# A change to a kernel

A Trainium2 kernel in raw Bass. Each change is traced through the code before it is run; then its result is given, and at the end why.

## The inputs

From the reference program:

~~~python
D_MODEL = 1024
BATCH = 1
SEQ = 512
DEPTH = 1
MIX_WIDTH = D_MODEL
NSA_WIDTH = MIX_WIDTH // 2
NSA_HEAD_DIM = 64
NSA_HEADS = NSA_WIDTH // NSA_HEAD_DIM
NSA_KV_HEADS = 2
NSA_GROUP = NSA_HEADS // NSA_KV_HEADS
NSA_KV_WIDTH = NSA_KV_HEADS * NSA_HEAD_DIM
CMP_STRIDE = 16
CMP_BLOCK = 2 * CMP_STRIDE
CMP_HIDDEN = 4 * NSA_HEAD_DIM
SEL_BLOCK = 64
N_SELECT = 16
WINDOW = 512
Q_BLOCK = 128
FORCED_SCORE = 1.0e4
MLSTM_WIDTH = MIX_WIDTH - NSA_WIDTH
MLSTM_HEADS = 4
MLSTM_V_DIM = MLSTM_WIDTH // MLSTM_HEADS
MLSTM_QK_DIM = MLSTM_V_DIM // 2
MLSTM_QK_WIDTH = MLSTM_HEADS * MLSTM_QK_DIM
MLSTM_CHUNK = 64
CONV_WIDTH = 4
REL_BUCKETS = 32
REL_MAX_DISTANCE = 128
MEM_TOKENS = 256
XATTN_HEADS = 4
XATTN_HEAD_DIM = D_MODEL // XATTN_HEADS
D_FF = -(-8 * D_MODEL // (3 * 256)) * 256
NORM_EPS = 1e-6
NEG_INF = -1.0e30
IN_WIDTH = sum(IN_SIZES)
IN_OFFSETS = tuple(int(o) for o in np.cumsum(IN_SIZES)[:-1])
DEPTH_2 = 2
N_A = DEPTH_2 // 2
N_B = DEPTH_2 - N_A
N_HEADS = 16
def setup_inputs(seed=0):
    out = dict(first_inputs(seed))
    for name, value in second_inputs(seed + 1).items():
        if name != "x":
            out[name + "_2"] = value
    return out
def setup_inputs(seed=0):
    import zlib
    import numpy as np
    out = dict(_drawn_inputs(seed))
    spreads = {}
    factors = {'cmp_pos_k': 8.0,
     'cmp_pos_v': 6.615,
     'conv_b': 5.522,
     'mlstm_norm': 3.57,
     'mix_norm_post': 3.404,
     'xattn_norm_pre': 4.263,
     'mem_norm': 2.747,
     'xattn_norm_post': 4.194,
     'ffn_norm_pre': 3.757,
     'ffn_norm_post': 5.925,
     'ffn1_norm_2': 8.0,
     'mix_norm_2': 8.0,
     'ffn2_norm_2': 8.0,
     'conv_b_pw1_2': 59.51,
     'conv_b_dw_2': 53.205,
     'conv_ln_g_2': 45.592,
     'conv_ln_b_2': 64.0,
     'conv_b_pw2_2': 61.584,
     'kv_norm_2': 26.468,
     'final_norm_2': 8.698}
    for name, (base, spread) in spreads.items():
        noise = np.random.default_rng([zlib.crc32(name.encode()), seed]).standard_normal(out[name].shape)
        drawn = base * np.exp(spread * noise) if base else spread * noise
        out[name] = __import__('jax').numpy.asarray(drawn.astype(out[name].dtype))
    for name, factor in factors.items():
        out[name] = (out[name] * factor).astype(out[name].dtype)
    return out
~~~

## The kernel

This version passes the check below. Parts that the changes do not touch are left out, as marked.

~~~python
import concourse.bass as bass
import numpy as np
from concourse import mybir
from contextlib import ExitStack
P = 128
D, S, MEM, DFF = 1024, 512, 256, 2816
HALF = 256
KC = D // P
FC = DFF // P
TB = S // P
DH = 64
NCMP = S // 16 - 1
# ... lines 13 to 27 left out
STAGES = [("in", 24, 24), ("cmp", 8, 0), ("out", 8, 8), ("xkv", 16, 16), ("xq", 8, 8), ("xo", 8, 8),
          ("gu0", 44, 44), ("dn0", 24, 8), ("gu1", 44, 44), ("dn1", 24, 8), ("pw1", 16, 16),
          ("pw2", 8, 8), ("gu2", 44, 44), ("dn2", 24, 8), ("kv", 16, 16), ("gu3", 44, 44),
          ("dn3", 24, 8), ("q", 8, 8), ("o", 8, 8), ("gu4", 44, 44), ("dn4", 24, 8)]
OPERANDS = [("mix", 8), ("cmp", 2), ("nsa", 4), ("ml", 4), ("mem", 8), ("xq", 8), ("xo", 8),
            ("gu0", 16), ("gu1", 16), ("pw1", 8), ("pw2", 8), ("gu2", 8), ("kv", 8), ("gu3", 8),
            ("q", 8), ("o", 8), ("gu4", 8)]
WHOLE = {"post_x": 4, "post_ffn": 7}
NORMS = [("mix", 8, 9, 1), ("mem", 8, 9, 1), ("post_mix", 8, 9, 1), ("xq", 8, 9, 1), ("post_x", 12, 13, 2), ("gu0", 0, 0, 2),
         ("post_ffn", 9, 10, 2), ("gu1", 0, 0, 2), ("pw1", 8, 9, 1), ("ln_mean", 0, 0, 1), ("ln_var", 8, 9, 1), ("gu2", 8, 9, 1),
         ("kv", 8, 9, 1), ("q", 8, 9, 1), ("gu4", 8, 9, 1), ("final", 8, 9, 1)]
X_PAIRS = {"post_x": 0, "post_ffn": 8}
VECTORS = [("mix_norm_pre", 8), ("mix_norm_post", 8), ("xattn_norm_pre", 8), ("mem_norm", 8),
           ("xattn_norm_post", 8), ("ffn_norm_pre", 8), ("ffn_norm_post", 8), ("ffn1_0", 8),
# ... lines 42 to 58 left out
ACTED0, _ = starts([("gu0", FC), ("gu1", FC), ("pw1", KC), ("gu2", FC), ("gu3", FC), ("gu4", FC)])
# ... lines 60 to 69 left out
class Steps:
    def __init__(self, eng, sem):
        self.eng, self.sem, self.base, self.n = eng, sem, 0, 0
    def done(self, instruction):
        self.eng.wait_ge(self.sem, self.mark(instruction))
# ... lines 75 to 78 left out
    def loop(self, n, per, peel=0):
        first = self.base + self.n
        for i in rounds(self.eng, n, peel):
            self.base, self.n = first + i * per, 0
            yield i
            assert self.n == per, (self.n, per)
        self.base, self.n = first + n * per, 0
def block_program(nc, t, out):
# ... lines 87 to 90 left out
    with ctx:
# ... lines 92 to 105 left out
        with ExitStack() as h:
            yb_h = held(h)("yb_h", KC * S)
        h_hi, h_lo = sb("h_hi", KC * S, f32r), sb("h_lo", KC * S, f32r)
# ... lines 109 to 137 left out
        with ExitStack() as ph:
            p = held(ph)
            yb_x, mem, rM = p("yb_x", KC * S), p("mem", KC * MEM), p("rM", MEM)
# ... lines 141 to 158 left out
        bank = [banks[i // 4][:, (i % 4) * S:(i % 4 + 1) * S] for i in range(8)]
# ... lines 160 to 166 left out
        squared, summed = sem("squared"), sem("summed")
        stat_done, root_done, r_done = sem("stat_done"), sem("root_done"), sem("r_done")
# ... lines 169 to 171 left out
        y_half, yb_late = sem("y_half"), sem("yb_late")
# ... lines 173 to 185 left out
        c_glu, c_diag, c_pe, c_taps, c_product_made, c_product_used, c_conv, c_cent, c_norm = (
            sem("c_" + n) for n in ("glu", "diag", "pe", "taps", "product_made", "product_used", "conv", "cent", "norm"))
# ... lines 188 to 195 left out
        def const(name, rows=P, lo=0, hi=None):
            size = dict(CONSTS)[name]
            return cst[0:rows, CST[name] + lo:CST[name] + (size if hi is None else hi)]
# ... lines 199 to 204 left out
        def tokens(half, n=HALF):
# ... lines 206 to 216 left out
        def _(sp):
# ... lines 218 to 259 left out
            stage("gu0", t["w_gu0"])
            stage_down("dn0", t["w_dn0"])
            stage("gu1", t["w_gu1"])
# ... lines 263 to 288 left out
        def _(pe):
# ... lines 290 to 294 left out
            def unit(q, j, dst, ks, hi, lo, start, stop, n=S, made=None, wait=op_lo):
                slot, q = j % RING, q + j // RING
                pe.wait_ge(w_lo_made, 4 * q + slot + 1)
                for i, k in enumerate(ks):
                    if made is not None:
                        pe.wait_ge(wait, made + k + 1)
                    at = slot * UNIT + i * P
                    parts = ((w_hi, hi), (w_lo, hi), (w_hi, lo))
# ... lines 303 to 312 left out
            def dense(name, hi, lo, operand, norm=None, n=S):
                for it in rounds(pe, stage_blocks[name] // 4, peel=1):
                    for j in range(4):
                        bank_free(B0[name] + 4 * it + j)
                        first = isinstance(it, int) and it == 0 and j == 0
                        unit(U0[name] // 4 + it, j, bank[j], range(KC), hi, lo, True, True, n,
                             made=R0[operand] if first else None)
                        if first and norm:
                            feature_sum(norm, n)
            def half_unit(q, j, dst, ks, hi, lo, half, start, stop):
                pe.wait_ge(w_lo_made, 4 * q + j + 1)
                for i, k in enumerate(ks):
                    at = j * UNIT + i * P
                    for m, (w, o) in enumerate(((w_hi, hi), (w_lo, hi), (w_hi, lo))):
                        last = nc.tensor.matmul(dst[:, 0:HALF], w[:, at:at + P], half_of(o, k, half), start=start and i == 0 and m == 0,
                                                stop=stop and i == len(ks) - 1 and m == 2)
                return last
            def pair_sum(post, half, b):
                pe.wait_ge(x_summed, X_PAIRS[post] + 4 * half + 4)
                for i in range(2):
                    last = nc.tensor.matmul(bank[b][:, 0:HALF], const("ones"), sq_x[:, half * S + i * HALF:half * S + (i + 1) * HALF],
                                            start=i == 0, stop=i == 1)
                last.then_inc(stat_done, 1)
            def half_sum(post, half, b):
                pe.wait_ge(summed, SUM0[post] + 1 + WHOLE[post] + (half + 1) * (KC - WHOLE[post]))
                nc.tensor.matmul(bank[b][:, 0:HALF], const("ones"), acc[:, tokens(half)], start=True, stop=True).then_inc(stat_done, 1)
            def dense_then_halves(name, hi, lo, operand, post):
                for j in range(4):
                    bank_free(B0[name] + j)
                    unit(U0[name] // 4, j, bank[j], range(KC), hi, lo, True, True, made=R0[operand] if j == 0 else None)
                for half in range(2):
                    for j in range(4):
                        if half == 0:
                            bank_free(B0[name] + 4 + j)
                        last = half_unit(U0[name] // 4 + 1, j, bank[4 * half + j], range(KC), hi, lo, half, True, True)
# ... lines 348 to 355 stand in the diff
                        for j in range(4):
                            if half == 0 and k == 0:
                                bank_free(B0[name] + j)
                                pe.wait_ge(w_lo_made, 4 * q + j + 1)
                            at = j * UNIT + k * P
                            for m, (w, o) in enumerate(((w_hi, hi), (w_lo, hi), (w_hi, lo))):
                                last = nc.tensor.matmul(bank[j][:, tokens(half)], w[:, at:at + P], half_of(o, k, half),
                                                        start=half == 0 and k == 0 and m == 0, stop=k == KC - 1 and m == 2,
# ... lines 364 to 372 stand in the diff
                    if isinstance(it, int) and it == 0:
                        continue
                    for j in range(4):
                        b = B0[name] + 4 * it + j
                        second = isinstance(it, int)
                        if not second or j == 3:
                            bank_free(b)
                        if second and j == 2:
                            pe.wait_ge(root_done, NORM[name] + 2)
                        unit(q + it, j, bank[gu_bank(it, j)], range(KC), hi, lo, True, True)
            def down_then_halves(name, f, post):
                for it in range(KC // 4):
                    for j in range(12 if it == 0 else 9):
                        b, r = divmod(j, 3)
                        k0, kn = DN_KS[r]
                        if r == 0:
                            bank_free(B0[name] + 4 * it + b)
                        unit(U0[name] // 4 + 3 * it, j, bank[b], range(k0, k0 + kn), a_hi, a_lo, r == 0, r == 2,
                             made=FC * f if it == 0 and b == 0 else None, wait=f_lo)
                bank_free(B0[name] + 7)
                for half in range(2):
                    for r, (k0, kn) in enumerate(DN_KS):
                        last = half_unit(U0[name] // 4 + 5, 1 + r, bank[3 + half], range(k0, k0 + kn), a_hi, a_lo, half, r == 0, r == 2)
                        if half:
                            last.then_inc(w_used, 1)
                        elif r == 2:
                            last.then_inc(y_half, 1)
                        if half == 1 and r == 0:
                            half_sum(post, 0, 0)
            def down(name, f):
                for it in rounds(pe, KC // 4, peel=1):
                    for j in range(12):
# ... lines 405 to 408 left out
                        first = isinstance(it, int) and it == 0 and b == 0
                        unit(U0[name] // 4 + 3 * it, j, bank[b], range(k0, k0 + kn), a_hi, a_lo, r == 0, r == 2,
                             made=FC * f if first else None, wait=f_lo)
# ... lines 412 to 416 left out
            for b in range(22):
                bank_free(b)
                unit(b // 4, b % 4, bank[b % 4], range(KC), h_hi, h_lo, True, True, made=R0["mix"] if b == 0 else None)
# ... lines 420 to 433 left out
            for j in range(2):
                slot = 2 + j
                pe.wait_ge(w_lo_made, 22 + j + 1)
                for i in range(4):
                    k = 4 * j + i
                    at = slot * UNIT + i * P
                    for m, (w, o) in enumerate(((w_hi, h_hi), (w_lo, h_hi), (w_hi, h_lo))):
# ... lines 441 to 558 left out
            def out_parts(j, k):
                at = j * UNIT + k * P
                for m, (w, o) in enumerate(((w_hi, h_hi), (w_lo, h_hi), (w_hi, h_lo))):
# ... lines 562 to 581 left out
            for j in range(4):
                bank_free(B0["out"] + 4 + j)
                unit(U0["out"] // 4 + 1, j, bank[j], range(KC), h_hi, h_lo, True, True)
            for it in range(2):
                for j in range(4):
                    bank_free(B0["xkv"] + 4 * it + j)
                    unit(U0["xkv"] // 4 + it, j, bank[j], range(KC), m_hi, m_lo, True, True, MEM,
                         made=R0["mem"] if it == 0 and j == 0 else None)
# ... lines 590 to 604 left out
            dense("xq", h_hi, h_lo, "xq", "xq")
            pe.wait_ge(evacuated, BEND["xq"])
            pe.wait_ge(v_stored, 14)
            for s in range(16 + 2):
                if s < 16:
                    hd, qb = divmod(s, TB)
                    if s >= 2:
                        pe.wait_ge(x_exp, s - 1)
                    for k in range(2):
                        last = nc.tensor.matmul(bank[s % 2][:, 0:MEM], qx[:, (2 * hd + k) * S + qb * P:(2 * hd + k) * S + (qb + 1) * P],
                                                cut(kx, 2 * hd + k, MEM), start=k == 0, stop=k == 1)
                    last.then_inc(x_qk, 1)
                r = s - 2
                if r >= 0:
                    hd, qb = divmod(r, TB)
                    pe.wait_ge(x_scaled, r + 1)
                    if r >= 2:
                        pe.wait_ge(x_pT, r - 1)
                    for k in range(2):
                        last = nc.tensor.transpose(bank[2 + r % 2][:, k * P:(k + 1) * P],
                                                   px[:, (r % 3) * MEM + k * P:(r % 3) * MEM + (k + 1) * P], ident)
                    last.then_inc(x_turned, 1)
                    if qb == 3:
                        pe.wait_ge(x_pT, r + 1)
                        for dv in range(2):
                            c = 2 * hd + dv
                            if c >= 2:
                                pe.wait_ge(op_lo, R0["xo"] + c - 1)
                            for k in range(2):
                                last = nc.tensor.matmul(bank[4 + dv][:], vx[:, k * D + c * P:k * D + (c + 1) * P],
                                                        pxT[:, ((hd % 2) * 2 + k) * S:((hd % 2) * 2 + k + 1) * S],
# ... lines 636 to 644 stand in the diff
                if j % 2 == 0:
                    pe.wait_ge(c_glu, c + 1)
                    pe.wait_ge(c_diag, c + 1)
                    if not (isinstance(pair, int) and pair == 0):
                        pe.wait_ge(c_taps, taps_done(pair - 1, TAPS_DVE, i))
                for k in range(TAPS_PE * (j % 2) // 2, TAPS_PE * (j % 2 + 1) // 2):
                    last = nc.tensor.matmul(bank[4 + i][:], diag_w[:, (i * TAPS_PE + k) * P:(i * TAPS_PE + k + 1) * P],
                                            u_conv[:, bass.ds(c * (S + PAD) + k, S)], start=k == 0, stop=k == TAPS_PE - 1)
                if j % 2:
                    last.then_inc(c_pe, 1)
            for it in rounds(pe, KC // 2, peel=2):
                first = isinstance(it, int) and it == 0
                for j in range(4):
                    bank_free(B0["pw1"] + 4 * it + j)
                    unit(U0["pw1"] // 4 + it, j, bank[j], range(KC), h_hi, h_lo, True, True,
                         made=R0["pw1"] if first and j == 0 else None)
                    if first and j == 0:
                        feature_sum("pw1")
                    if not first:
                        taps(it - 1, j)
            for j in range(4):
                taps(KC // 2 - 1, j)
            pe.wait_ge(root_done, NORM["pw1"] + 1)
            for c in range(KC):
                pe.wait_ge(c_conv, c + 1)
# ... lines 670 to 673 left out
            dense("gu2", h_hi, h_lo, "gu2", "gu2")
            down("dn2", 2)
            dense("kv", h_hi, h_lo, "kv", "kv")
            dense("gu3", h_hi, h_lo, "gu3")
            down("dn3", 3)
            dense("q", h_hi, h_lo, "q", "q")
# ... lines 680 to 700 left out
            def stick_sums(g, jj):
# ... lines 702 to 711 left out
                for kb, lo, n in ((1, 0, P), (0, P, 2 * P)):
                    at = STICKS[kb][0] + 2 * P
                    last = nc.tensor.matmul(z[:, at:at + n], const("minus_ones"), s_later[:, a0 + lo:a0 + lo + n],
# ... lines 715 to 735 left out
            for it in rounds(pe, KC // 2, peel=1):
                first = isinstance(it, int) and it == 0
                for jj in range(4):
                    stick_scores(it, jj)
                    if not (first and jj == 0):
                        stick_sums(4 * it + jj - 1, jj - 1)
                    if not (first and jj < 2):
# ... lines 743 to 747 left out
            dense("gu4", h_hi, h_lo, "gu4", "gu4")
# ... lines 749 to 751 left out
        def _(act):
            steps = Steps(act, act_step)
            def split(name, it, per, j):
                q, slot = U0[name] // RING + it * (per // RING) + j // RING, j % RING
                if isinstance(q, int) and 4 * q + slot >= UNITS:
                    return
                act.wait_ge(raw_in[slot], 16 * (q + 1))
                if not (isinstance(q, int) and q == 0):
                    act.wait_ge(w_used, 4 * q + slot - 3)
                nc.scalar.activation(cut(w_hi, slot, UNIT), cut(w_raw, slot, UNIT), ACT.Copy).then_inc(w_hi_made, 1)
            def chunk(norm, c, k, gain, src=x, hi=h_hi, n=S):
                if not (isinstance(c, int) and c == 0 and NORM[norm] == 0):
                    act.wait_ge(summed, SUM0[norm] + c)
                nc.scalar.activation(sq[:, (k % 2) * S:(k % 2) * S + n], cut(src, c, n), ACT.Square).then_inc(squared, 1)
                if gain is not None:
                    nc.scalar.activation(cut(hi, c, n), cut(src, c, n), ACT.Copy, scale=col(gain, c)).then_inc(op_hi, 1)
# ... lines 768 to 770 left out
            def stage(name, norm=None, after=None, per=4, peel=0, posted_first=False):
                n_it = (UEND[name] - U0[name]) // per
                for it in rounds(act, n_it, peel=max(peel, 1 if norm else 0)):
                    for j in range(per):
                        if not (posted_first and isinstance(it, int) and it == 0):
                            split(name, it, per, j + 2)
                        if isinstance(it, int) and it == 0 and j == 0 and norm and not posted_first:
                            root(norm)
                        if after:
                            after(it, j)
            def gate_up(name, f, norm, posted_first=False):
# ... lines 782 to 788 left out
                stage(name, norm, inner, posted_first=posted_first)
            def down(name, norm, gain, src=x):
                def result(it, j):
                    if j % 3 == 2:
                        c = 4 * it + j // 3
                        act.wait_ge(evacuated, B0[name] + c + 1)
                        chunk(norm, c, j // 3, gain, src)
                stage(name, None, result, per=12, peel=2 if name == "dn4" else 0)
            def post_tile(norm, src, dst, gain, c, half=None):
                n, at = (S, 0) if half is None else (HALF, half * HALF)
                act.wait_ge(summed, SUM0[norm] + c + (1 if half is None else 1 + half * (KC - WHOLE[norm])))
                nc.scalar.activation(sq[:, 0:n], src[:, 0:n], ACT.Square).then_inc(squared, 1)
                nc.scalar.activation(dst[:, c * S + at:c * S + at + n], src[:, 0:n], ACT.Copy,
                                     scale=col(gain, c)).then_inc(yb_late if half else evacuated, 1)
            def half_root(name, half, b):
                act.wait_ge(stat_done, NORM[name] + half + 1)
                nc.scalar.activation(rB[:, tokens(half)], bank[b][:, 0:HALF], ACT.Sqrt, scale=1.0 / D,
                                     bias=const("norm_eps")).then_inc(root_done, 1)
            def operand_pair(post, base, gain, half, p):
                act.wait_ge(posted, base + 4 * half + p + 1)
                for c in (2 * p, 2 * p + 1):
                    nc.scalar.activation(half_of(h_hi, c, half), half_of(x, c, half), ACT.Copy, scale=col(gain, c)).then_inc(op_hi, 1)
                if p:
                    act.wait_ge(x_summed, X_PAIRS[post] + 4 * half + p)
                dst = cut(sq_x, half) if p == 0 else cut(sq, 1)
                nc.scalar.activation(both(dst), pair_of(x, p, half), ACT.Square).then_inc(x_squared, 1)
# ... lines 815 to 844 left out
            for u in range(8):
                split("cmp", 0, 4, u + 2)
                if u == 3:
                    act.wait_ge(m_abs, 2)
                    steps.done(nc.scalar.activation(ml_rows[4], ml_rows[4], ACT.Exp, scale=-1.0))
# ... lines 850 to 856 left out
            for c in rounds(act, 4):
# ... lines 858 to 877 left out
                nc.scalar.activation(cut(h_hi, c), bank[4][:], ACT.Copy).then_inc(op_hi, 1)
# ... lines 879 to 899 left out
            for hd in range(4):
                act.wait_ge(m_out, hd + 1)
                nc.scalar.activation(cut(h_hi, 4 + hd), cut(h_ml, hd), ACT.Copy).then_inc(op_hi, 1)
# ... lines 903 to 905 left out
            for u in range(8):
# ... lines 907 to 911 left out
                chunk("post_mix", u, u, None, yb_x)
# ... lines 913 to 925 left out
            for s in range(16 + 2):
# ... lines 927 to 932 left out
                r = s - 2
                if r >= 0:
                    hd, qb = divmod(r, TB)
                    act.wait_ge(x_turned, r + 1)
                    if qb == 0 and hd >= 2:
                        act.wait_ge(x_pv, 2 * hd - 2)
                    for k in range(2):
                        at = ((hd % 2) * 2 + k) * S + qb * P
                        last = nc.scalar.activation(pxT[:, at:at + P], bank[2 + r % 2][:, k * P:(k + 1) * P], ACT.Copy)
                    last.then_inc(x_pT, 1)
                    if qb == 3:
                        for dv in range(2):
                            act.wait_ge(x_pv, 2 * hd + dv + 1)
                            nc.scalar.activation(cut(h_hi, 2 * hd + dv), bank[4 + dv][:], ACT.Copy).then_inc(op_hi, 1)
            for j in range(4):
                split("xo", 0, 4, j + 2)
                act.wait_ge(w_used, U0["xo"] + j + 1)
                post_tile("post_x", bank[j], yb_x, "xattn_norm_post", j)
            for j in range(2):
                split("xo", 1, 4, j + 2)
            for j in range(4):
                act.wait_ge(y_half, j + 1)
                post_tile("post_x", bank[j], yb_x, "xattn_norm_post", 4 + j, 0)
            half_root("post_x", 0, 0)
            for j in range(4):
# ... lines 958 to 975 stand in the diff
                for j in range(12):
                    if 12 * it + j + 2 < 24:
                        split("dn0", it, 12, j + 2)
                    c = 4 * it + j // 3
                    if j % 3 == 2 and c < 7:
                        act.wait_ge(w_used, U0["dn0"] + 3 * c + 3)
                        post_tile("post_ffn", bank[c % 4], yb_h, "ffn_norm_post", c)
            act.wait_ge(y_half, 5)
            post_tile("post_ffn", bank[3], yb_h, "ffn_norm_post", 7, 0)
# ... lines 985 to 998 stand in the diff
            down("dn1", "pw1", "mix_0")
            def products(pair, n0, n1):
                for n in range(n0, n1):
                    s, i = divmod(n, TAPS_POOL)
                    c, k = 2 * pair + s, TAPS_PE + i
                    at = 2 * TAPS_POOL * pair + n
                    if i == 0:
                        act.wait_ge(c_glu, c + 1)
                    if not (isinstance(pair, int) and pair == 0 and n < 2):
                        act.wait_ge(c_product_used, at - 1)
                    nc.scalar.activation(cut(c_product, n % 2), u_conv[:, bass.ds(c * (S + PAD) + k, S)], ACT.Identity,
                                         scale=col("w_dw", c * TAPS + k),
                                         bias=col("b_dw", c) if i == 0 else const("zero")).then_inc(c_product_made, 1)
            def diagonals(c, slot):
                if not (isinstance(c, int) and c < 2):
                    act.wait_ge(c_pe, c - 1)
                for k in range(TAPS_PE):
                    at = (slot * TAPS_PE + k) * P
                    last = nc.scalar.activation(diag_w[:, at:at + P], ident, ACT.Copy, scale=col("w_dw", c * TAPS + k))
                last.then_inc(c_diag, 1)
            def glu(it, j):
                first = isinstance(it, int) and it == 0
                if first and j == 0:
                    act.wait_ge(w_used, UEND["dn1"])
                if j == 0 and not first:
# ... lines 1024 to 1026 left out
                if not first:
# ... lines 1028 to 1040 left out
            for c in range(KC):
                act.wait_ge(c_norm, c + 1)
                steps.done(nc.scalar.activation(cut(cv, c), cut(cv, c), ACT.Silu, scale=col("ln_g", c), bias=col("ln_b", c)))
                nc.scalar.activation(cut(o_hi, c), cut(cv, c), ACT.Copy).then_inc(op_hi, 1)
            def result(name, norm, gain):
                def after(it, j):
                    act.wait_ge(evacuated, B0[name] + 4 * it + j + 1)
                    chunk(norm, 4 * it + j, j, gain)
# ... lines 1049 to 1062 left out
            for c in range(KC):
                nc.scalar.activation(cut(h_hi, c), cut(x, c), ACT.Copy, scale=col("ffn1_1", c)).then_inc(op_hi, 1)
# ... lines 1065 to 1074 left out
            def stick_weights(g, jj, first=False):
                act.wait_ge(s_sum, g + 1)
                if not first:
# ... lines 1078 to 1083 left out
            for it in steps.loop(KC // 2, 4, peel=1):
                first = isinstance(it, int) and it == 0
                for jj in range(4):
# ... lines 1087 to 1089 left out
                    steps.done(nc.scalar.activation(e, e, ACT.Exp))
                    if not (first and jj == 0):
                        stick_weights(g - 1, jj - 1, first and jj < 3)
                    nc.scalar.activation(e, e, ACT.Ln, bias=const("one")).then_inc(s_log, 1)
                    if jj % 2 == 0:
                        act.wait_ge(s_v, 2 * it + jj // 2 + 1)
                        if not first:
                            act.wait_ge(s_pv, g - 2)
                        nc.scalar.activation(cut(v_st, jj // 2), bank[7][:], ACT.Copy).then_inc(s_vout, 1)
                    elif not (first and jj == 1):
# ... lines 1100 to 1111 left out
        def _(dve):
            steps = Steps(dve, dve_step)
            V = nc.vector
            def split(name, it, per, j):
                q, slot = U0[name] // RING + it * (per // RING) + j // RING, j % RING
                if isinstance(q, int) and 4 * q + slot >= UNITS:
                    return
                dve.wait_ge(w_hi_made, 4 * q + slot + 1)
                V.tensor_tensor(cut(w_lo, slot, UNIT), cut(w_raw, slot, UNIT), cut(w_hi, slot, UNIT).bitcast(f32), sub).then_inc(w_lo_made, 1)
            def lo_part(operand, c, gain, src=x, hi=h_hi, lo=h_lo, n=S):
                dve.wait_ge(op_hi, R0[operand] + c + 1)
                hi_c = cut(hi, c, n).bitcast(f32)
                if gain is None:
                    V.tensor_tensor(cut(lo, c, n), cut(src, c, n), hi_c, sub).then_inc(op_lo, 1)
                else:
                    V.scalar_tensor_tensor(cut(lo, c, n), cut(src, c, n), col(gain, c), hi_c, mult, sub).then_inc(op_lo, 1)
# ... lines 1128 to 1135 left out
            def stage(name, norm, result, per=4, peel=0, count=0, posted_first=False):
                n_it = (UEND[name] - U0[name]) // per
                peel = max(peel, 2 if posted_first else 1 if norm else 0)
                if norm and not posted_first:
                    split(name, 0, per, 2)
                    steps.done(factor(norm))
                for it in steps.loop(n_it, count, peel):
                    for j in range(per):
                        if not (norm and isinstance(it, int) and it == 0 and (j == 0 or posted_first)):
# ... lines 1145 to 1147 left out
            def gate_up(name, f, norm, posted_first=False):
# ... lines 1149 to 1161 left out
                stage(name, norm, inner, posted_first=posted_first)
            def down(name, operand, gain, by=0.5):
                def result(it, j):
                    if j % 3 == 2:
                        c = 4 * it + j // 3
                        V.scalar_tensor_tensor(cut(x, c), bank[j // 3][:], by, cut(x, c), mult, add).then_inc(evacuated, 1)
                        if gain is None:
                            return
                        lo_part(operand, c, gain)
                stage(name, None, result, per=12, peel=2 if name == "dn4" else 0)
            def post_chunk(c, yb, gain):
                dst = (t0, t1)[c % 2]
                steps.done(V.scalar_tensor_tensor(dst[:], cut(yb, c), col(gain, c), rB[:], mult, mult))
                V.tensor_tensor(cut(x, c), cut(x, c), dst[:], add).then_inc(posted, 1)
            def half_factor(name, half):
                dve.wait_ge(root_done, NORM[name] + half + 1)
                return V.reciprocal(rB[:, tokens(half)], rB[:, tokens(half)])
            def post_pair(yb, made, half, p):
                dve.wait_ge(*made(half, p))
                dst = both((t0, t1)[p % 2][:])
                r = rB[:, tokens(half)].unsqueeze(1).to_broadcast([P, 2, HALF])
                steps.done(V.tensor_tensor(dst, pair_of(yb, p, half), r, mult))
                V.tensor_tensor(pair_of(x, p, half), pair_of(x, p, half), dst, add).then_inc(posted, 1)
            def lo_pair(operand, gain, half, p):
                for c in (2 * p, 2 * p + 1):
                    dve.wait_ge(op_hi, R0[operand] + KC * half + c + 1)
                    V.scalar_tensor_tensor(half_of(h_lo, c, half), half_of(x, c, half), col(gain, c),
                                           half_of(h_hi, c, half).bitcast(f32), mult, sub).then_inc(op_lo, 1)
            def add_squares(norm, half, p):
                i = X_PAIRS[norm] + 4 * half + p
                dve.wait_ge(x_squared, i + 1)
                if p == 0:
                    dve.sem_inc(x_summed, 1)
# ... lines 1195 to 1208 stand in the diff
                    post_pair(yb, made, 1, p)
                    add_squares(norm, 1 if p else 0, p - 1 if p else 3)
                    if p:
# ... lines 1212 to 1221 stand in the diff
                dve.wait_ge(v_turned, i + 1)
                V.tensor_copy(dst, bank[5 + par][:, 0:n].rearrange("p (b f) -> p b f", f=P)).then_inc(v_stored, 1)
            V.memset(r_bias[:, 0:P], NEG).then_inc(bias_fill, 1)
            dve.wait_ge(vec_in, 16)
            for c in range(KC):
                dve.wait_ge(x_in[c // 2], 16)
                lo_part("mix", c, "mix_norm_pre")
                if c % 4 == 3:
                    split("in", 0, 4, c // 4)
            dve.wait_ge(cst_in, 16)
            dve.wait_ge(bias_psum, 1)
            V.tensor_copy(r_bias[0:8, P:HBM_BIAS], bank[6][0:8, :]).then_inc(bias_sb, 1)
            V.memset(u_pad[:], 0.0).then_inc(pad_done, 1)
            V.memset(g_raw[:], 0.0).then_inc(pad_done, 1)
            split("in", 0, 4, 2)
            steps.done(factor("mix"))
            dve.wait_ge(pad_done, 2)
            idx = 0
            for b in range(22):
                if b:
                    split("in", 0, 4, b + 2)
                dve.wait_ge(w_used, b + 1)
                src = bank[b % 4][:]
                if b < 4:
                    scaled(cut(qT, b), src, by=DH ** -0.5).then_inc(evacuated, 1)
                elif b < 6:
# ... lines 1248 to 1253 left out
                    for par in range(2):
                        for head in range(2):
                            s4 = t0[head * DH:(head + 1) * DH, :].rearrange("p (ch m e) -> p e m ch", e=2, m=8)[:, par]
                            for late in range(2):
                                V.tensor_copy(g[par * DH:(par + 1) * DH, 8 * late:8 * late + 8, head * NCMP:(head + 1) * NCMP],
                                              s4[:, :, late:late + NCMP]).then_inc(gather_part, 1)
# ... lines 1260 to 1273 left out
                elif b < 18:
# ... lines 1275 to 1278 left out
                    for k in range(4):
# ... lines 1280 to 1284 left out
                        if k < 3:
                            steps.done(last)
# ... lines 1287 to 1308 left out
            def hidden_bias(w):
                for f in range(2):
                    dst = cut(cmp_h, 2 * w + f, GW)
                    steps.done(V.tensor_copy(dst, bank[2 * w + f][:, GW:2 * GW]))
                    V.tensor_tensor(dst, bank[2 * w + f][:, 0:GW], dst, add).then_inc(hid_bias, 1)
            row = lambda k: ml_rows[k]
            def gate_rows_1():
                dve.wait_ge(gb_in, 16)
                bi, bf = gbias[0:4, 0:1], gbias[0:4, 1:2]
                steps.done(V.tensor_copy(row(0), gsb[MI:MI + 4, :]))
                steps.done(V.tensor_copy(row(1), gsb[MF:MF + 4, :]))
                steps.done(V.tensor_scalar(row(0), row(0), bi, None, add))
                steps.done(V.tensor_scalar(row(1), row(1), bf, None, add))
                V.scalar_tensor_tensor(row(4), row(1), -1.0, row(1), mult, amax).then_inc(m_abs, 1)
                V.memset(row(5), 0.0).then_inc(m_abs, 1)
            def gate_rows_2():
                dve.wait_ge(m_soft, 1)
                dve.wait_ge(m_abs, 2)
                steps.done(V.scalar_tensor_tensor(row(1), row(1), 0.0, row(4), amin, sub))
                steps.done(V.tensor_tensor_scan(row(2), row(1), row(5), 0.0, add, amin))
                steps.done(V.tensor_copy(row(1), row(2)))
                steps.done(V.tensor_tensor(row(0), row(0), row(1), sub))
                steps.done(V.tensor_tensor_scan(row(2), row(0), row(0), 0.0, amax, amax))
                steps.done(V.scalar_tensor_tensor(row(3), row(1), -1.0, row(2), mult, sub))
# ... lines 1333 to 1350 left out
            def nsa_lo(c):
                dve.wait_ge(op_hi, R0["nsa"] + c + 1)
                V.tensor_tensor(cut(h_lo, c), bank[4][:], cut(h_hi, c).bitcast(f32), sub).then_inc(op_lo, 1)
            for c in steps.loop(4, 4 + NI, peel=1):
                V.tensor_copy(q_st[:], cut(qT, c)).then_inc(n_q, 1)
                last = None
                for half in range(2):
                    steps.done(V.tensor_copy(backwards(half), cut(toep, c + 4 * half)))
                    src = gate[:].rearrange("p (q h n) -> p q h n", h=2, n=12)[:, :, half, bass.ds(3 * c, 3)]
                    steps.done(V.tensor_copy(gate_st[:, half * 12:(half + 1) * 12].rearrange("p (q r) -> p q r", r=3), src))
                if not isinstance(c, int):
                    nsa_lo(c - 1)
                for s in range(NI + 1):
# ... lines 1364 to 1375 left out
                    if r >= 0:
# ... lines 1377 to 1380 left out
                        steps.done(V.reciprocal(inv, small[:, 12 + r % 2:13 + r % 2]))
# ... lines 1382 to 1388 left out
            def ml_finish(hd):
                dve.wait_ge(m_pv, 4 * hd + 4)
                dve.wait_ge(m_floor, hd + 1)
                steps.done(V.scalar_tensor_tensor(t0[:], bank[6 + hd % 2][:], -1.0, floor[:], mult, amax))
                steps.done(V.tensor_tensor(t0[:], bank[6 + hd % 2][:], t0[:], amax))
                steps.done(V.reciprocal(t0[:], t0[:]))
# ... lines 1395 to 1415 left out
            for hd in range(4):
                dve.wait_ge(m_factor, hd + 1)
                steps.done(V.scalar_tensor_tensor(cut(h_ml, hd), cut(h_ml, hd), col("mlstm_norm", hd), bank[FACTOR_BANK[hd]][:], mult, mult))
                V.tensor_tensor(cut(h_ml, hd), cut(h_ml, hd), cut(mo, hd), mult).then_inc(m_out, 1)
                dve.wait_ge(op_hi, R0["ml"] + hd + 1)
                V.tensor_tensor(cut(h_lo, 4 + hd), cut(h_ml, hd), cut(h_hi, 4 + hd).bitcast(f32), sub).then_inc(op_lo, 1)
# ... lines 1422 to 1424 left out
            for u in range(8):
                if u >= 2:
                    split("out", 0, 4, u + 2)
                if u == 1:
                    factor("mem", rM, MEM).then_inc(r_done, 1)
                dve.wait_ge(w_used, U0["out"] + u + 1)
                V.tensor_copy(cut(yb_x, u), bank[u % 4][:]).then_inc(evacuated, 1)
            split("xkv", 0, 4, 2)
            steps.done(factor("post_mix"))
            dve.wait_ge(r_done, 1)
            for u in range(8):
                if u:
                    split("xkv", 0, 4, u + 2)
                post_chunk(u, yb_x, "mix_norm_post")
# ... lines 1439 to 1456 left out
                        turn_in(i - 1, (j - 1) % 2, vx3[:, :, bass.ds((4 * it + j - 1) * P, P)], MEM)
                turn_in(6 + 4 * it + 3, 1, vx3[:, :, bass.ds((4 * it + 3) * P, P)], MEM)
            def xq_out(it, j):
                scaled(cut(qx, 4 * it + j), bank[j][:], by=256 ** -0.5).then_inc(evacuated, 1)
            stage("xq", "xq", xq_out)
            for s in range(16 + 1):
                if s < 16:
                    dve.wait_ge(x_qk, s + 1)
                    V.tensor_reduce(small[:, 8 + s % 2:9 + s % 2], bank[s % 2][:, 0:MEM], AX.X, amax, negate=True).then_inc(x_max, 1)
                r = s - 1
                if r >= 0:
                    dve.wait_ge(x_exp, r + 1)
                    inv = small[:, 16 + r % 2:17 + r % 2]
                    steps.done(V.reciprocal(inv, small[:, 12 + r % 2:13 + r % 2]))
                    V.tensor_scalar(cut(px, r % 3, MEM), cut(px, r % 3, MEM), inv, None, mult).then_inc(x_scaled, 1)
                if s >= 6 and s % 4 == 2 or s == 16:
                    heads = [(s - 6) // 4] if s < 16 else [3]
                    for hd in heads:
                        for dv in range(2):
                            c = 2 * hd + dv
                            dve.wait_ge(op_hi, R0["xo"] + c + 1)
                            V.tensor_tensor(cut(h_lo, c), bank[4 + dv][:], cut(h_hi, c).bitcast(f32), sub).then_inc(op_lo, 1)
            for u in range(2, 8):
                split("xo", 0, 4, u)
            def xo_made(half, p):
# ... lines 1482 to 1488 stand in the diff
            def dn0_made(half, p):
                if half == 0 or p < 3:
# ... lines 1491 to 1497 stand in the diff
            def taps(pair, i0, i1):
                for i in range(i0, i1):
                    for s in range(2):
                        c = 2 * pair + s
                        cv_c = cut(cv, c)
                        k = TAPS - TAPS_DVE + i
                        if i == 0:
                            dve.wait_ge(c_glu, c + 1)
                        else:
                            dve.wait_ge(c_taps, taps_done(pair, i - 1, s))
                        if i == TAPS_DVE:
                            dve.wait_ge(c_pe, c + 1)
                            done = V.tensor_tensor(cv_c, cv_c, bank[4 + s][:], add)
                        else:
                            u, w = u_conv[:, bass.ds(c * (S + PAD) + k, S)], col("w_dw", c * TAPS + k)
                            if i == 0:
                                done = V.tensor_scalar(cv_c, u, w, None, mult)
                            else:
                                done = V.scalar_tensor_tensor(cv_c, u, w, cv_c, mult, add)
                        done.then_inc(c_taps, 1)
            quarters = [(TAPS_DVE + 1) * j // 4 for j in range(5)]
            split("pw1", 0, 4, 2)
            steps.done(factor("pw1"))
            dve.wait_ge(pad_done, 3)
            for it in rounds(dve, KC // 2, peel=1):
                first = isinstance(it, int) and it == 0
                for j in range(4):
                    if not (first and j == 0):
                        split("pw1", it, 4, j + 2)
                    if not first:
                        taps(it - 1, quarters[j], quarters[j + 1])
                    if j == 2 or j == 0 and not first:
# ... lines 1530 to 1542 left out
            steps.done(factor("ln_var"))
# ... lines 1544 to 1548 left out
            def result(name, operand, gain, bias):
                def after(it, j):
                    c = 4 * it + j
                    V.scalar_tensor_tensor(cut(x, c), bank[j][:], 0.0 if bias is None else col(bias, c), cut(x, c), add, add).then_inc(evacuated, 1)
                    lo_part(operand, c, gain)
# ... lines 1554 to 1577 left out
            for it in rounds(dve, KC // 2, peel=1):
                first = isinstance(it, int) and it == 0
                for jj in range(4):
# ... lines 1581 to 1583 left out
                    if not (first and jj < 2):
# ... lines 1585 to 1595 left out
                    if jj % 2 and not (first and jj == 1):
# ... lines 1597 to 1601 left out
            steps.done(factor("final"))
# ... lines 1603 to 1605 left out
        def _(pool):
# ... lines 1607 to 1642 left out
            sum_post("post_x")
            sum_post("post_ffn")
# ... lines 1645 to 1667 left out
_VECTORS = {
    "mix_norm_pre": "mix_norm_pre", "mix_norm_post": "mix_norm_post", "xattn_norm_pre": "xattn_norm_pre",
    "mem_norm": "mem_norm", "xattn_norm_post": "xattn_norm_post", "ffn_norm_pre": "ffn_norm_pre",
# ... lines 1671 to 1688 left out
def constants():
    r = np.arange(P)
    one = np.ones((P, P), np.float32)
    made = {
# ... lines 1693 to 1701 left out
    return np.ascontiguousarray(np.concatenate([made[n] for n, _ in CONSTS], axis=1), dtype=np.float32)
# ... lines 1703 to 1722 left out
    half = lambda m: np.split(m, 2, axis=1)
# ... lines 1724 to 1755 left out
~~~

## The check

Each version is built for the chip and then run in the instruction-level simulator with its race detector on. The run must end, and the outputs must be finite and agree with the reference within bounds. A version can fail by a data race, a semaphore race, a deadlock, NaN or inf, wrong values, a read of memory that it has not written, or a refusal by the build. The simulator fills memory that was never written with NaN and refuses most reads of bytes that still belong to an earlier tile.

## Change 1, to the kernel above

~~~diff
--- before.py
+++ after.py
@@ -348,8 +348,10 @@
                         last.then_inc((y_half, w_used)[half], 1)
                         if half == 1 and j == 0:
                             half_sum(post, 0, 0)
-            def dense_after_post(name, hi, lo, operand, post):
+            def dense_after_post(name, hi, lo, operand, post, late):
                 q = U0[name] // 4
+                if not late:
+                    half_sum(post, 1, 5)
                 for half in range(2):
                     for k in range(KC):
                         pe.wait_ge(op_lo, R0[operand] + KC * half + k + 1)
@@ -364,9 +366,9 @@
                                                         skip_group_check=True)
                             if half == 1 and k == KC - 1:
                                 last.then_inc(w_used, 1)
-                        if half == 0 and k == 1:
-                            half_sum(post, 1, 4)
-                        if half == 1 and k == 3:
+                        if half == 0 and k == 0 and late:
+                            half_sum(post, 1, 5)
+                        if half == 1 and k == 1:
                             pair_sum(post, 0, 7)
                 pair_sum(post, 1, 6)
                 for it in rounds(pe, stage_blocks[name] // 4, peel=2):
@@ -636,9 +638,9 @@
                                                         start=k == 0, stop=k == 1)
                             last.then_inc(x_pv, 1)
             dense_then_halves("xo", h_hi, h_lo, "xo", "post_x")
-            dense_after_post("gu0", h_hi, h_lo, "gu0", "post_x")
+            dense_after_post("gu0", h_hi, h_lo, "gu0", "post_x", True)
             down_then_halves("dn0", 0, "post_ffn")
-            dense_after_post("gu1", h_hi, h_lo, "gu1", "post_ffn")
+            dense_after_post("gu1", h_hi, h_lo, "gu1", "post_ffn", False)
             down("dn1", 1)
             def taps(pair, j):
                 i, c = j // 2, 2 * pair + j // 2
@@ -958,18 +960,18 @@
                 split("gu0", 0, 4, j)
                 act.wait_ge(w_used, U0["xo"] + 4 + j + 1)
                 post_tile("post_x", bank[4 + j], yb_x, "xattn_norm_post", 4 + j, 1)
-                if j:
-                    operand_pair("post_x", 8, "ffn_norm_pre", 0, j - 1)
-            half_root("post_x", 1, 4)
+                if j % 2:
+                    operand_pair("post_x", 8, "ffn_norm_pre", 0, j // 2)
+            operand_pair("post_x", 8, "ffn_norm_pre", 0, 2)
+            half_root("post_x", 1, 5)
             operand_pair("post_x", 8, "ffn_norm_pre", 0, 3)
             def second_half(name, post, base, gain):
                 for p in range(4):
                     operand_pair(post, base, gain, 1, p)
-                    if p == 1:
-                        half_root(name, 0, 7)
-                for j in (4, 5):
-                    split(name, 0, 4, j)
+                half_root(name, 0, 7)
+                split(name, 0, 4, 4)
                 half_root(name, 1, 6)
+                split(name, 0, 4, 5)
             second_half("gu0", "post_x", 8, "ffn_norm_pre")
             gate_up("gu0", 0, "gu0", posted_first=True)
             for it in range(2):
@@ -985,14 +987,14 @@
             split("gu1", 0, 4, 0)
             half_root("post_ffn", 0, 0)
             split("gu1", 0, 4, 1)
+            split("gu1", 0, 4, 2)
             operand_pair("post_ffn", 16, "ffn1_0", 0, 0)
-            split("gu1", 0, 4, 2)
             act.wait_ge(w_used, UEND["dn0"])
             post_tile("post_ffn", bank[4], yb_h, "ffn_norm_post", 7, 1)
             split("gu1", 0, 4, 3)
             operand_pair("post_ffn", 16, "ffn1_0", 0, 1)
             operand_pair("post_ffn", 16, "ffn1_0", 0, 2)
-            half_root("post_ffn", 1, 4)
+            half_root("post_ffn", 1, 5)
             operand_pair("post_ffn", 16, "ffn1_0", 0, 3)
             second_half("gu1", "post_ffn", 16, "ffn1_0")
             gate_up("gu1", 1, "gu1", posted_first=True)
@@ -1195,14 +1197,14 @@
                 else:
                     dve.wait_ge(x_summed, i)
                     V.tensor_tensor(cut(sq_x, half), cut(sq_x, half), cut(sq, 1), add).then_inc(x_summed, 1)
-            def post_halves(norm, yb, made, name, gain, first):
+            def post_halves(norm, yb, made, name, gain, splits):
                 steps.done(half_factor(norm, 0))
                 for p in range(4):
                     post_pair(yb, made, 0, p)
                     if p:
                         add_squares(norm, 0, p - 1)
-                    if p >= first:
-                        split(name, 0, 4, p)
+                    for u in splits[p]:
+                        split(name, 0, 4, u)
                     lo_pair(name, gain, 0, p)
                 steps.done(half_factor(norm, 1))
                 for p in range(4):
@@ -1212,10 +1214,11 @@
                         lo_pair(name, gain, 1, p - 1)
                 lo_pair(name, gain, 1, 3)
                 add_squares(norm, 1, 3)
+                half_factor(name, 0).then_inc(r_done, 1)
                 split(name, 0, 4, 4)
-                steps.done(half_factor(name, 0))
+                half_factor(name, 1).then_inc(r_done, 1)
                 split(name, 0, 4, 5)
-                steps.done(half_factor(name, 1))
+                dve.wait_ge(r_done, 3 + 2 * (X_PAIRS[norm] // 8))
             def backwards(half):
                 return toep_st[:, half * S:(half + 1) * S][:, ::-1]
             def turn_in(i, par, dst, n):
@@ -1482,7 +1485,7 @@
                 if half == 0 or p < 2:
                     return evacuated, B0["xo"] + 2 * p + 2
                 return yb_late, 2 * p - 2
-            post_halves("post_x", yb_x, xo_made, "gu0", "ffn_norm_pre", 0)
+            post_halves("post_x", yb_x, xo_made, "gu0", "ffn_norm_pre", ((0, 1), (2, 3), (), ()))
             gate_up("gu0", 0, "gu0", posted_first=True)
             for u in range(2, 24):
                 split("dn0", 0, 12, u)
@@ -1491,7 +1494,7 @@
                     return evacuated, B0["dn0"] + 2 * p + 2
                 return yb_late, 5
             split("gu1", 0, 4, 0)
-            post_halves("post_ffn", yb_h, dn0_made, "gu1", "ffn1_0", 1)
+            post_halves("post_ffn", yb_h, dn0_made, "gu1", "ffn1_0", ((1, 2), (3,), (), ()))
             gate_up("gu1", 1, "gu1", posted_first=True)
             down("dn1", "pw1", "mix_0")
             V.memset(u_conv[:].rearrange("p (c n) -> p c n", n=S + PAD)[:, :, 0:PAD], 0.0).then_inc(pad_done, 1)
~~~

### Trace

1. Hunks in order.
 - `dense_after_post`: gains `late`; the second-half norm sum goes to bank 5, either first or after k=0; `pair_sum(post, 0, 7)` moves from k=3 to k=1.
 - PE calls: gu0 True, gu1 False.
 - ACT, post_x: operand pairs 0 and 1 follow j=1 and j=3, pair 2 follows the loop; `half_root` reads bank 5. `second_half`: root 0, split 4, root 1, split 5, all after the four pairs.
 - ACT, post_ffn: split 2 goes before pair 0; the root reads bank 5.
 - DVE `post_halves`: split lists; two `r_done` increments and one wait replace two `steps.done` calls.
 - DVE calls: `((0, 1), (2, 3), (), ())` for gu0 and `((1, 2), (3,), (), ())` for gu1.

2. Bank 5 in gu0. Its old contents are the xo second half, `bank[4 * half + j]` with j=1, read by ACT's `post_tile("post_x", bank[4 + j], ...)` as a Square and then a Copy. Can the sum overwrite it before the Copy? PE first passes `pe.wait_ge(op_lo, R0[operand] + KC * half + k + 1)` for k=0. That op_lo comes from `lo_pair` 0, which waits for op_hi from `operand_pair` 0, issued on ACT after the j=1 Copy. The Trainium skill's PSUM page makes ScalarE's queue strict FIFO, and an engine-attached increment fires at completion, so the Copy is over. `half_sum` also waits for summed SUM0+1+4+8 = SUM0+13, after all eight half tiles. Bank 5 is clear.

3. Bank 5 in gu1. The sum is now PE's first action. dn0's split tile lies in `bank[3 + half]`, so banks 3 and 4; whole tiles use `bank[b]`, 0 to 3. A sum into bank 4 would meet the last Copy, since summed follows only its Square. Bank 5 holds nothing of dn0; its last use was in gu0, and dn0's operands wait on f_lo derived from those results. The wait is SUM0+1+7+2 = SUM0+10, reached after `post_tile("post_ffn", bank[4], yb_h, "ffn_norm_post", 7, 1)`.

4. Could gu1 deadlock, with PE waiting for the sum before any gu1 matmul? ACT reaches that tile after splits 0, 1, 2, pair 0 and `act.wait_ge(w_used, UEND["dn0"])`. Split 2 needs w_used U0+2-3 = U0-1, given by dn0's second-half r=1. Between r=0 and r=1 PE runs `half_sum(post, 0, 0)`, needing SUM0+9: the bank 3 tile, which ACT squares before these splits. Pair 0 needs posted 17: DVE gets there after `split("gu1", 0, 4, 0)` and `half_factor`, which follow ACT's split 0 and root 0. DVE's splits 1 and 2 precede `lo_pair` 0, but ACT has made both before pair 0. PE finishes dn0 without any gu1 operand. The chain has no cycle.

5. gu1 remainder. DVE p=1: post_pair 1, add_squares 0 (x_squared 9, from ACT pair 0), split 3, which ACT makes after the last post tile. ACT pair 1 then needs posted 18 and x_summed 9, both issued before DVE split 3. PE's k=0 needs w_lo_made for four slots; DVE makes 0, 1, 2, 3 in that order. ACT's root 1 follows the sum, which PE has issued without operands.

6. gu0 first half on the same question. DVE p=0: splits 0 and 1, which ACT makes at j=0 and j=1 before pair 0; then `lo_pair` 0. p=1: post_pair 1 (posted 10), add_squares 0 (x_squared 1, x_summed 1), splits 2 and 3, made by ACT at j=2 and j=3. ACT pair 1 comes after j=3 and needs posted 10 and x_summed 1. Pair 2 needs posted 11 and x_summed 2; DVE reaches these after `lo_pair` 1, whose op_hi pair 1 gives before its x_summed wait. Then ACT waits in `half_root("post_x", 1, 5)`: PE needs four w_lo slots and one op_lo, all made, plus the pool sums of tiles already squared. Pair 3 needs posted 12 and x_summed 3; DVE's add_squares 2 needs x_squared 3, from pair 2 before the root. It runs to the end.

7. `pair_sum(post, 0, 7)` at half 1, k=1. It waits for x_summed X_PAIRS+4. DVE issues add_squares(0, 3) at second-half p=0, before `lo_pair(1, 0)` at p=1, and PE has already waited for the latter's second op_lo. Bank 7's last Copy in gu0 precedes ACT pair 1, whose op_lo values k=2 and 3 of half 0 awaited. Bank 6 closes the same way. No wait points backwards.

8. sq buffers. Pair 0 writes `cut(sq_x, half)`; later pairs write `cut(sq, 1)` only after x_summed X_PAIRS+4*half+p. For half 1, p=1 that is 5, past add_squares(0, 3), which makes 4. `post_tile` squares go to `sq[:, 0:n]`, at most the first S columns, so interleaving them differently does not overlap.

9. rB overwritten by the moved roots? `half_root(name, 0, 7)` writes tokens(0); `post_pair` half 0 read them, and ACT has waited for posted through half 1, p=3. Root 1 writes tokens(1) after the same wait. `posted` is incremented by the add behind `steps.done` of the rB read, so every read is over.

10. `second_half` against DVE's tail. ACT: root 0 needs stat_done from pair_sum 0; split 4 needs w_used U0+1, PE's half 1 k=7, j=0; root 1 needs pair_sum 1, waiting for x_summed X_PAIRS+8; then split 5. DVE: `lo_pair(1, 3)`, add_squares(1, 3), factor 0, split 4, factor 1, split 5: the same order, with the last x_summed add issued before DVE waits for any of these roots. PE reaches pair_sum 1 without either split. Nothing waits in a ring.

11. Banks of the next round. `gu_bank` is left out. Does an early unit overwrite banks 7, 6 or 5 before ACT's root reads them? Unit 4 waits for `w_lo_made`, made by DVE's split 4 behind factor 0's root_done wait, covering bank 7. Unit 5 sits behind factor 1's wait, covering bank 6. Bank 5's root preceded factor(norm, 1) and all half-1 op_lo. Whatever the mapping, those reads precede; j=2 also has its explicit root wait.

12. r_done. Printed increments: `factor("mem", rM, MEM).then_inc(r_done, 1)` gives 1. post_x adds 2: the wait is 3 + 2*(0//8) = 3. post_ffn adds 2: 3 + 2*(8//8) = 5. Both reciprocals are therefore finished before `gate_up` reads rB. Between them only split 4 and split 5 run, touching w buffers. The printed earlier wait is `r_done` 1, already passed. Any use in left-out lines cannot be seen.

13. Fewer `steps.done` calls. Does a count break? These calls stand outside `steps.loop`, and `self.n` is taken as it stands when a loop begins, so its assertion is unaffected.

14. Weighing: no printed line yields a cycle, an unordered overwrite or a wrong count. The riskiest new access is the bank 5 sum issued first in gu1; it is closed by dn0 using only banks 0 to 4 and by the summed wait of SUM0+10. The residual doubt is unseen r_done uses. The version is expected to pass.

Verdict before the run: it passes the check (chance of passing: 83 in 100).

### Result

The version passed the check. It also gave the right result on a Trainium2 chip.

## Why change 1 passed

A near version failed with a data race:

~~~text
PsumBankConflict: PSUM bank conflict (core 0): PE WRITE(bank1) and the earlier Activation READ(bank1) both use PSUM bank 4, partitions 0-31, and nothing orders them: the earlier instruction is Activation instruction #631 and engine PE is only synchronized with Activation instructions through #630.
Prior Instruction I-17054 : ACT Activation out=[dt.float32@yb_h_set+3840:[[4096, 128], [1, 256]]] in=[dt.float32@bank1_set:[[2048, 128], [1, 256]], 0, dt.float32@vec_set+55:[[472, 128], [1, 1]], 0] func=ActivationFunctionType.Copy  update:S[yb_late]++1
[cut]
~~~

From that version to this one:

~~~diff
--- before.py
+++ after.py
@@ -352,5 +352,5 @@
                 q = U0[name] // 4
                 if not late:
-                    half_sum(post, 1, 4)
+                    half_sum(post, 1, 5)
                 for half in range(2):
                     for k in range(KC):
@@ -368,5 +368,5 @@
                                 last.then_inc(w_used, 1)
                         if half == 0 and k == 0 and late:
-                            half_sum(post, 1, 4)
+                            half_sum(post, 1, 5)
                         if half == 1 and k == 1:
                             pair_sum(post, 0, 7)
@@ -964,5 +964,5 @@
                     operand_pair("post_x", 8, "ffn_norm_pre", 0, j // 2)
             operand_pair("post_x", 8, "ffn_norm_pre", 0, 2)
-            half_root("post_x", 1, 4)
+            half_root("post_x", 1, 5)
             operand_pair("post_x", 8, "ffn_norm_pre", 0, 3)
             def second_half(name, post, base, gain):
@@ -995,5 +995,5 @@
             operand_pair("post_ffn", 16, "ffn1_0", 0, 1)
             operand_pair("post_ffn", 16, "ffn1_0", 0, 2)
-            half_root("post_ffn", 1, 4)
+            half_root("post_ffn", 1, 5)
             operand_pair("post_ffn", 16, "ffn1_0", 0, 3)
             second_half("gu1", "post_ffn", 16, "ffn1_0")
~~~

The riskiest access is `half_sum(post, 1, 5)` as PE's first gu1 action, under `if not late:`. Its only wait is `summed` at SUM0+1+7+2 = SUM0+10. `post_tile` raises `squared` on its Square, and a second activation, the Copy, reads the bank afterwards. So the sum can start while the last Copy still reads bank 4.

The near version wrote the sum there. Its message names an Activation Copy to yb_h at 3840 = 7*512 + 256, updating `yb_late`: this is `post_tile("post_ffn", bank[4], yb_h, "ffn_norm_post", 7, 1)`. PE was synchronized only through #630, likely the Square; #631 was not covered. The shown message does not name the PE write, but the only PE writes that the diff moves off bank 4 are the `half_sum(post, 1, 4)` calls, and the gu0 one precedes dn0, so it is the sum under `if not late:`.

With bank 5 the write misses that Copy: dn0 uses `bank[b]`, 0 to 3, and `bank[3 + half]`, 3 and 4. Bank 5's older gu0 contents are consumed before dn0's operands, which PE awaits through `wait=f_lo`; the producing lines are left out.

Before the change, bank 4 was safe at k == 1: PE had passed `pe.wait_ge(w_lo_made, 4 * q + j + 1)` for j = 3, and ACT issued `split("gu1", 0, 4, 3)` after the Copy.

The rule, in the message and the Trainium skill's PSUM page, is that two engines on one bank and quadrant must be ordered.

The trace in hindsight. The forecast was right. Step 3 decided it, naming the hazard the near version met: "A sum into bank 4 would meet the last Copy, since summed follows only its Square". Recounted: SUM0+13 for post_x, SUM0+10 for post_ffn, `r_done` 3 and 5, `w_used` U0-1 and U0+1 all hold. One claim goes too far: step 11's "Whatever the mapping, those reads precede". Split 4 stands before root 1 on ACT and before factor 1 on DVE, so of root 0's and root 1's reads unit 4 is ordered only after that of bank 7; had `gu_bank` sent it to bank 6, nothing printed would order it after root 1's read.

Steps 3, 11 and 12 rest partly on left-out lines: the f_lo producers and the pool sums, `gu_bank`, and other `r_done` uses. The passing run settles these doubts for the checker; on the chip only a right result is reported.

To carry over. When a matmul is moved ahead of the waits that used to precede it, check that its remaining semaphore covers the last reader of its PSUM bank, and not merely an earlier instruction on the same tile; otherwise check that its bank has no such reader.
